# A change to a kernel

A Trainium2 kernel in raw Bass. Each change is traced through the code before it is run; then its result is given, and at the end why.

## The inputs

From the reference program:

~~~python
D_MODEL = 1024
BATCH = 1
SEQ = 512
DEPTH = 1
GRID_W = 64
CTX_LEN = 256
F_GROUPS = 4
F_GROUP_DIM = 128
F_WIDTH = F_GROUPS * F_GROUP_DIM
DN_HEADS = 8
DN_HEAD_DIM = 128
DN_WIDTH = DN_HEADS * DN_HEAD_DIM
DN_CHUNK = 64
SHORT_CONV = 5
N_DIR = 2
N_BRANCH = 2
COL_A = 0
COL_B = COL_A + N_DIR * DN_HEADS
COL_K = COL_B + N_DIR * DN_HEADS
COL_V = COL_K + DN_WIDTH
COL_Q = COL_V + DN_WIDTH
COL_Z = COL_Q + DN_WIDTH
COL_F = COL_Z + DN_WIDTH
COL_G = COL_F + F_WIDTH
IN_COLS = COL_G + N_BRANCH * D_MODEL
PEER_HEADS = 8
PEER_N_KEYS = 128
PEER_EXPERTS = PEER_N_KEYS * PEER_N_KEYS
PEER_KEY_DIM = 256
PEER_TOPK = 16
PEER_TOKEN_BLOCK = 128
N_MOD = 6
DEEPNORM_ALPHA = (2 * DEPTH) ** 0.25
DEEPNORM_BETA = (8 * DEPTH) ** -0.25
LN_EPS = 1e-6
RMS_EPS = 1e-6
L2_EPS = 1e-6
kernel_name = "hybrid_fnet_deltanet_peer_dit_layer"
_drawn_inputs = setup_inputs
def setup_inputs(seed: int = 0) -> dict:
    key = jax.random.key(seed)
    ks = jax.random.split(key, 20)
    def nrm(k, shape, s):
        return jax.random.normal(k, shape, jnp.float32) * s
    dir_shape = (DEPTH, N_DIR, DN_HEADS)
    dt = jnp.exp(jax.random.uniform(ks[9], dir_shape, jnp.float32, math.log(1e-3), math.log(1e-1)))
    return {
        'x': nrm(ks[0], (BATCH, SEQ, D_MODEL), 1.0),
        'c': nrm(ks[1], (BATCH, D_MODEL), 1.0),
        'ctx': nrm(ks[2], (BATCH, CTX_LEN, D_MODEL), 1.0),
        'c_ctx': nrm(ks[3], (D_MODEL,), 1.0),
        'w_ada': nrm(ks[4], (DEPTH, D_MODEL, N_MOD * D_MODEL), 0.5 * D_MODEL ** -0.5),
        'b_ada': nrm(ks[5], (DEPTH, N_MOD * D_MODEL), 0.02),
        'w_in': nrm(ks[6], (DEPTH, D_MODEL, IN_COLS), D_MODEL ** -0.5),
        'conv_w': nrm(ks[7], (DEPTH, SHORT_CONV, 3 * DN_WIDTH), SHORT_CONV ** -0.5),
        'a_log': jnp.log(jax.random.uniform(ks[8], dir_shape, jnp.float32, 1.0, 16.0)),
        'dt_bias': dt + jnp.log(-jnp.expm1(-dt)),
        'dn_norm_w': 1.0 + nrm(ks[10], (DEPTH, DN_HEAD_DIM), 0.02),
        'w_four': nrm(ks[11], (DEPTH, F_WIDTH, D_MODEL), F_WIDTH ** -0.5),
        'w_dn': nrm(ks[12], (DEPTH, DN_WIDTH, D_MODEL), DN_WIDTH ** -0.5),
        'w_out': nrm(ks[13], (DEPTH, D_MODEL, D_MODEL), DEEPNORM_BETA * D_MODEL ** -0.5),
        'ln_g': 1.0 + nrm(ks[14], (DEPTH, 2, D_MODEL), 0.02),
        'ln_b': nrm(ks[15], (DEPTH, 2, D_MODEL), 0.02),
        'peer_w_query': nrm(ks[16], (DEPTH, D_MODEL, PEER_HEADS * PEER_KEY_DIM), D_MODEL ** -0.5),
        'peer_sub_keys': nrm(ks[17], (DEPTH, PEER_HEADS, 2, PEER_N_KEYS, PEER_KEY_DIM // 2),
                             (PEER_KEY_DIM // 2) ** -0.5),
        'peer_u': nrm(ks[18], (DEPTH, PEER_EXPERTS, D_MODEL), D_MODEL ** -0.5),
        'peer_v': nrm(ks[19], (DEPTH, PEER_EXPERTS, D_MODEL), DEEPNORM_BETA * PEER_HEADS ** -0.5),
    }
def setup_inputs(seed=0):
    import zlib
    import numpy as np
    out = dict(_drawn_inputs(seed))
    spreads = {}
    factors = {'ctx': 8.0,
     'c_ctx': 8.0,
     'b_ada': 6.666,
     'a_log': 5.816,
     'dt_bias': 3.064,
     'dn_norm_w': 8.0}
    for name, (base, spread) in spreads.items():
        noise = np.random.default_rng([zlib.crc32(name.encode()), seed]).standard_normal(out[name].shape)
        drawn = base * np.exp(spread * noise) if base else spread * noise
        out[name] = __import__('jax').numpy.asarray(drawn.astype(out[name].dtype))
    for name, factor in factors.items():
        out[name] = (out[name] * factor).astype(out[name].dtype)
    return out
~~~

## The kernel

This version passes the check below. Parts that the changes do not touch are left out, as marked.

~~~python
import math
from contextlib import ExitStack
import numpy as np
import concourse.bass as bass
from concourse import mybir
F32 = mybir.dt.float32
F32R = mybir.dt.float32r
U32 = mybir.dt.uint32
ACT = mybir.ActivationFunctionType
ALU = mybir.AluOpType
AX = mybir.AxisListType
P = 128
D = 1024
KB = D // P
SEQ, CTX, GRID_W = 512, 256, 64
LAT = SEQ // P
# ... lines 17 to 22 left out
TAPS = 5
LEVELS = 7
HB = P // 2
FG = 4
PH, PK, TOPK = 8, 128, 16
ALPHA = 2.0 ** 0.25
LN_EPS = 1e-6
RMS_EPS = 1e-6
L2_EPS = 1e-6
FAR = -1.0e30
GTOK = 64
TK_N = 24
CD_N, CD_EXP = 56, 48
V_LOAD = 8
RADIX = SEQ // P
LINE = 512
N_IT = PK // (2 * V_LOAD) - 1
G_PARTS = 4
G_STORE = (0, 2, 4, 5)
GL_PARTS, GQ_PARTS = 2, 3
FACTOR_PARTS = GL_PARTS + GQ_PARTS
T_HEAD = 0
T_F = T_HEAD + 4 * H
T_FOUR = T_F + FG
T_MERGE = T_FOUR + 4
T_OUT = T_MERGE + 3 * KB
T_QUERY = T_OUT + 2 * KB
T_RAW = T_OUT + 4
U_Q = PH
T_U = T_QUERY + 2 * PH + U_Q
T_V = T_U + PK - U_Q
T_ALL = T_V + PK
DT = SEQ - P
U_CD = (15, 14, 14, 14)
E_LATE = 2
X_CD = U_Q
X_G = X_CD + sum(U_CD)
# ... lines 60 to 66 stand in the diff
XO_BANK = ((2, 3), *V_BANK)
def raw_slot(n):
    return n % 2 if n < T_RAW else n % RAW
def raw_loads(n):
    if n < T_RAW:
        return n // 2 + 1
    return (T_RAW // 2 if n % RAW < 2 else 0) + (n - T_RAW) // RAW + 1
RING = 4
RAW = 4
ADA_FIRST = 2 * KB
ADA_ALL = 6 * KB
ADA_W = 512
ADA_K = 2
C_ID = 0
C_U = C_ID + P
C_NEG = C_U + 2 * P
C_LVL = C_NEG + 2 * P
C_IDH = C_LVL + LEVELS * HB
C_ONE = C_IDH + P
C_IOTA = C_ONE + P
C_DFT = C_IOTA + P
C_SEL = C_DFT + 3 * P
C_ALL = C_SEL + 2
ADA_G = 4
def constants():
    c = np.zeros((P, C_ALL), np.float32)
    r = np.arange(P)
    c[:, C_ID:C_ID + P] = np.eye(P)
    j, i = r[:, None], r[None, :]
    c[:, C_U:C_U + P] = j <= i
    c[:, C_U + P:C_U + 2 * P] = j >= i
    c[:, C_NEG:C_NEG + P] = np.where(j <= i, 0.0, FAR)
    c[:, C_NEG + P:C_NEG + 2 * P] = np.where(j >= i, 0.0, FAR)
    for lv in range(LEVELS):
        s = 1 << lv
# ... lines 102 to 118 left out
def bc(ap, n):
    shape = [int(s) for s in ap.shape]
    return ap.unsqueeze(len(shape)).to_broadcast([*shape, n])
def rep(ap, n):
    shape = [int(s) for s in ap.shape]
    return ap.unsqueeze(1).to_broadcast([shape[0], n, *shape[1:]])
# ... lines 125 to 137 left out
def layer_kernel(nc, A):
    stack = ExitStack()
    with stack:
# ... lines 141 to 144 left out
        bank = [stack.enter_context(nc.psum_tensor(f"bank{i}", [P, 512], F32)) for i in range(2)]
# ... lines 146 to 158 left out
        hole_i = buf.branch()("hole_i", [KB, SEQ])
        lat_hi = buf("lat_hi", [KB, SEQ], F32R)
        hole_j = buf.branch()("hole_j", [KB, SEQ])
# ... lines 162 to 182 left out
        after = buf.branch()
# ... lines 184 to 279 left out
        e_dot = spent("e_dot", [P])
# ... lines 281 to 283 left out
        eidT = after("eidT", [3, DT])
        gu = after("gu", [4, DT])
# ... lines 286 to 305 left out
        gs = after.branch()("gs", [2, P, GTOK])
        gc_dram = nc.dram_tensor("gc_dram", (H, NU * P), F32, kind="Internal").ap()
        g_dram = nc.dram_tensor("g_dram", (DT // GTOK, P, PK, GTOK), F32, kind="Internal").ap()
        x1_dram = nc.dram_tensor("x1_dram", (LAT, P, D), F32, kind="Internal").ap()
        gu_dram = nc.dram_tensor("gu_dram", (PK, P, DT), F32, kind="Internal").ap()
        top = buf.branch()
        top.at = (nc.sbuf_usable_end - 4 * (ROWS + 1) * D) // 32 * 32
        assert max(keys.at, after.at + 4 * 2 * P * GTOK) <= top.at
        after.facing(weights)
        c_hi = after("c_hi", [4, DT], F32R)
        c_lo = after("c_lo", [4, DT], F32R)
        cf = after("cf", [2, DT])
        gl = [m("gl%d" % j, [V_LOAD, DT]) for j, m in enumerate((after, spare))]
        gq = [m("gq%d" % j, [DT // GTOK, V_LOAD, GTOK]) for j, m in enumerate((after, spare))]
# ... lines 320 to 322 left out
        rows = top("rows", [ROWS, D])
# ... lines 324 to 431 left out
        e_free = sem("e_free")
        row_id = sem("row_id")
        row_in = sems("row_in", ROWS // 2)
        row_used = sem("row_used")
# ... lines 436 to 440 left out
        oh_i_done = sem("oh_i_done")
        oh_j_done = sem("oh_j_done")
# ... lines 443 to 471 left out
        def pairs(t, lv, c0, n, p0=0, np_=P):
            s = 1 << lv
            return bass.AP(t[:, :, :, :].tensor, p0 * NDIR * NCH * HB + c0 * HB,
# ... lines 475 to 477 left out
        def per_head(t, h):
            return t[:, bass.ds(h * NU, NU)]
        def one(t, h, u):
            return t[:, bass.ds(h * NU + u, 1)]
# ... lines 482 to 490 left out
        P_KIND = (0, 0, 1, 1, 2)
# ... lines 492 to 505 left out
        def _(sp_):
# ... lines 507 to 560 left out
            with sp_.Fori(0, H - 1) as h:
# ... lines 562 to 575 left out
            with sp_.Fori(2, mid) as i:
# ... lines 577 to 581 left out
            with sp_.Fori(mid, (T_RAW - T_F) // 2) as i:
# ... lines 583 to 596 left out
            with sp_.Fori(1, (PK - U_Q) // 4 - 2) as i:
# ... lines 598 to 600 left out
            def load_gl(q, slot, part):
                n = V_LOAD // GL_PARTS
                own = slice(part * n, (part + 1) * n)
                src = gu_dram.rearrange("(q i) p t -> q p i t", i=V_LOAD)
                sp_.dma_start(gl[slot][:, own, :], src[q, :, own, :]).then_inc(v_full[slot], 16)
            def load_gq(q, slot, part):
                n = DT // GTOK // GQ_PARTS
                own = slice(part * n, (part + 1) * n)
                src = g_dram.rearrange("g j (q i) t -> q j g (i t)", i=V_LOAD)
                sp_.dma_start(gq[slot][:, own, :, :].rearrange("p g i t -> p g (i t)"),
                              src[q, :, own, :]).then_inc(v_full[slot], 16)
# ... lines 612 to 616 left out
            for j in range(2):
                sp_.wait_ge(gs_st[j], DT // GTOK // 2 * G_PARTS * 16)
# ... lines 619 to 647 left out
            with sp_.Fori(1, N_IT) as r_:
# ... lines 649 to 658 left out
        def _(act):
# ... lines 660 to 674 left out
            for k in range(KB):
# ... lines 676 to 679 left out
                nc.scalar.activation(hm[:, k % 2, CTX:], bank[k % 2][:, :], ACT.Identity, bias=mods[:, k, 0:1],
                                     scale=mods[:, KB + k, 0:1]).then_inc(hin_mod, 1)
# ... lines 682 to 698 left out
            def middle_tap(n, o):
# ... lines 700 to 704 left out
                nc.scalar.activation(cv[:, o % 2, 0:size], bank[P_BANK[o]][:, 0:size], ACT.Copy,
                                     scale=cwm[:, P_KIND[o]:P_KIND[o] + 1]).then_inc(center, 1)
# ... lines 707 to 712 left out
            def square_q(n):
                act.wait_ge(sq_sum, n)
                act.wait_ge(silu, n * 5 + 5)
                nc.scalar.activation(sqq[:, :], qT[:, :], ACT.Square, scale=math.sqrt(RMS_EPS * P)).then_inc(sq_done, 1)
# ... lines 717 to 720 left out
            def identity_x(n):
                act.wait_ge(mx_mm, n * 14)
                nc.scalar.copy(Xh[:, :, :, :].rearrange("p d c n -> p (d c) n"), rep(ident_h, NU)).then_inc(id_done, 1)
            def identity_xt(n):
                act.wait_ge(xtt_mm, n * 12)
                act.wait_ge(xt_done, n * 18)
                nc.scalar.copy(XTh[:, :, :, :].rearrange("p d c n -> p (d c) n"), rep(ident_h, NU)).then_inc(id_done, 1)
            def zero_xt():
                nc.scalar.activation(XT[:, :, :, :].rearrange("p d c n -> p (d c) n"), rep(ident, NU), ACT.Copy,
                                     scale=0.0).then_inc(id_done, 1)
# ... lines 731 to 736 left out
            def silu_z(n):
                act.wait_ge(proj, n * 6 + 6)
                nc.scalar.activation(flat3(dn[:, bass.ds(n, 1), :]), bank[P_BANK[Z_LAT]][:, :], ACT.Silu).then_inc(z_done, 1)
# ... lines 740 to 746 left out
            def values(n, chunks, src):
# ... lines 748 to 751 left out
                for i, c in enumerate(chunks):
                    nc.scalar.activation(Vt[:, c, :], src[:, i * P:(i + 1) * P], ACT.Copy,
                                         scale=invr[:, c:c + 1]).then_inc(vev, 1)
            def square_o(h):
                act.wait_ge(o_done, h + 1)
                act.wait_ge(ssqo, h)
                nc.scalar.activation(sqo_t[:, :], bank[2][:, :], ACT.Square, scale=1.0 / math.sqrt(P)).then_inc(sqo, 1)
# ... lines 759 to 839 left out
            with act.Fori(1, H - 1) as h:
# ... lines 841 to 884 left out
            with act.Fori(0, 2) as i:
                for m in range(4):
# ... lines 887 to 892 left out
                    nc.scalar.copy(mg_hi[:, bass.ds(i * 4 + m, 1), :], ma[:, 2:3, :]).then_inc(mgh, 1)
# ... lines 894 to 905 left out
            def modulate(dst, src, k):
                nc.scalar.activation(dst, src, ACT.Identity, bias=mods[:, 3 * KB + k, 0:1],
                                     scale=mods[:, 4 * KB + k, 0:1]).then_inc(hin_mod, 1)
# ... lines 909 to 929 left out
            def act_u(i, per, x):
                act.wait_ge(a_mm, i * per + (x + 1))
                act.wait_ge(gu_st[x % 4], i * (per * 4) + x // 4 * 16 + 16)
                nc.scalar.activation(gu[:, x % 4, :], bank[6 + x % 2][:, 0:DT], ACT.Gelu).then_inc(gelu, 1)
            def act_u_kept(x):
                act.wait_ge(a_mm, x + 1)
                nc.scalar.activation(gl[0][:, x - (PK - V_LOAD), :], bank[6 + x % 2][:, 0:DT],
# ... lines 937 to 939 left out
                act.wait_ge(s_mm, s + 1)
                nc.scalar.copy(sc[:, s % 2, :, :].rearrange("p a b -> p (a b)"), bank[4 + s % 2][:, :]).then_inc(s_ev, 1)
            for i in range(2):
                for j in range(PH):
                    act.wait_ge(q_mm, i * PH + (j + 1))
                    nc.scalar.copy(qq[:, j % RING, :], bank[j % 2][:, :]).then_inc(q_ev, 1)
                    if i + j:
                        keep_scores(i * PH + j - 1)
                    hi_n(T_QUERY + RING + 3 * (j // 2) + j % 2, i, 12)
                    if j % 2:
                        act_u(i, 4, j // 2)
                        hi_n(T_QUERY + RING + 3 * (j // 2) + 2, i, 12)
            keep_scores(2 * PH - 1)
            def keep_experts(b):
                act.wait_ge(e_tr, b)
                nc.scalar.copy(eidT[:, :, b * P - P:b * P],
                               bank[4][:, 0:3 * P].rearrange("p (a b) -> p a b", a=3)).then_inc(e_free, 1)
            def soft(b):
                for j in range(U_CD[b]):
                    if b > 1 and j == E_LATE:
                        keep_experts(b - 1)
                    act_u(0, 0, X_CD + sum(U_CD[:b]) + j)
                    hi_n(T_U + RING + sum(U_CD[:b]) + j)
                    if j == 8:
                        act.wait_ge(cd, b * CD_N + CD_EXP)
                        nc.scalar.activation(bf[5][:, :, :], bf[4][:, :, :], ACT.Exp).then_inc(cd_exp, 1)
            act.wait_ge(s_ev, 2 * PH)
            nc.scalar.copy(bank[5][:, 0:P], iota).then_inc(e_free, 1)
            for b in range(LAT):
                soft(b)
            keep_experts(LAT - 1)
            def store_g(i, j, part):
                n = PK // G_PARTS
                own = slice(part * n, (part + 1) * n)
# ... lines 974 to 979 stand in the diff
                    for z in range(2):
# ... lines 981 to 986 stand in the diff
                    nc.scalar.activation(gu[:, x % 4, :], bank[6 + x % 2][:, 0:DT], ACT.Gelu).then_inc(gelu, 1)
                    n = T_U + x - U_Q + RING
                    act.wait_ge(raw_full[raw_slot(n)], i * (2 * GTOK // 8 // RAW * 16) + raw_loads(n) * 16)
# ... lines 990 to 1000 stand in the diff
            def first_factors():
                own_gu = gu_dram.rearrange("(q i) p t -> q p i t", i=V_LOAD)[0]
                own_g = g_dram.rearrange("g j (q i) t -> q j g (i t)", i=V_LOAD)[0]
                for part in range(GL_PARTS):
                    n = V_LOAD // GL_PARTS
                    own = slice(part * n, (part + 1) * n)
                    act.dma_start(gl[1][:, own, :], own_gu[:, own, :]).then_inc(v_full[1], 16)
                for part in range(GQ_PARTS):
                    n = DT // GTOK // GQ_PARTS
                    own = slice(part * n, (part + 1) * n)
                    act.dma_start(gq[1][:, own, :, :].rearrange("p g i t -> p g (i t)"),
                                  own_g[:, own, :]).then_inc(v_full[1], 16)
            for x in range(X_END, PK):
                if x == PK - V_LOAD:
                    for j in range(2):
                        act.wait_ge(gs_st[j], DT // GTOK // 2 * G_PARTS * 16)
                if x == PK - 4:
                    act.dma_start(gb2[:, 0, :], A["ln"][1].partition_broadcast(P)).then_inc(ld_gb, 16)
                    act.dma_start(gb2[:, 1, :], A["ln"][3].partition_broadcast(P)).then_inc(ld_gb, 16)
                if x < PK - V_LOAD:
                    act_u(0, 0, x)
                else:
                    act_u_kept(x)
                if x == PK - 1:
                    first_factors()
                hi_n(T_U - U_Q + x + RING)
                if x - X_END < G_PARTS:
                    store_g(DT // GTOK // 2 - 1, 1, x - X_END)
                if x >= PK - 4:
                    act_c(0, x - (PK - 4))
            def act_v(i, y):
                act.wait_ge(v_mm, i * 4 + (y + 1))
                act_c(i * 4, y + 4)
                hi_n(T_V + RING + y, i, 4)
            for y in range(4):
                act_v(0, y)
                if y == 0:
                    act.wait_ge(row_used, P)
                    nc.scalar.activation(e_act[:, :], e_dot[:, :], ACT.Gelu).then_inc(dot_act, 1)
            with act.Fori(1, PK // 4 - 1) as i:
                for y in range(4):
                    act_v(i, y)
            for t in range(LAT - 1):
                act.wait_ge(ln_rstd, 2 * LAT + 1 + t + 1)
                if t == LAT - 2:
                    act.wait_ge(ln_rstd, 2 * LAT + 1 + LAT)
                    for i in range(2):
                        nc.scalar.activation(xo[:, t, i * 512:(i + 1) * 512], bank[XO_BANK[t][i]][:, :], ACT.Identity,
                                             bias=shift, scale=rstd[:, t:t + 1]).then_inc(ln_out, 1)
                    break
                for i in range(2):
                    act.wait_ge(ln_gain, 2 * LAT + 2 * t + i + 1)
                    nc.scalar.activation(xo[:, t, i * 512:(i + 1) * 512], bank[XO_BANK[t][i]][:, :], ACT.Copy,
                                         scale=rstd[:, t:t + 1]).then_inc(ln_out, 1)
        @block.gpsimd
        def _(pool):
# ... lines 1057 to 1077 left out
            def normalise(f):
# ... lines 1079 to 1082 left out
                nc.gpsimd.tensor_mul(rst[:, :, :], bc(rno[:, :], P), rep(ones, LAT)).then_inc(rst_done, 1)
# ... lines 1084 to 1087 left out
            def inverse(h, fin):
# ... lines 1089 to 1092 left out
                nc.gpsimd.tensor_mul(kS[:, :].rearrange("p (c n) -> p c n", n=P), kT[:, :].rearrange("p (c n) -> p c n", n=P),
                                     rep(ones, NCH)).then_inc(kd_done, 1)
# ... lines 1095 to 1098 left out
                for d in range(NDIR):
                    nc.gpsimd.tensor_mul(units(Kd)[:, :, d, :, :], Kn[:, :, :].rearrange("p (g c) n -> p g c n", g=NG),
                                         bc(kd_scale[:, :, d, :], P)).then_inc(kd_done, 1)
# ... lines 1102 to 1112 left out
            with pool.Fori(1, H - 1) as h:
# ... lines 1114 to 1122 left out
            with pool.Fori(1, (T_RAW - T_F) // 4 - 1) as i:
# ... lines 1124 to 1131 left out
                pool.wait_ge(hin_hi, 2 * KB + g + 1)
                nc.gpsimd.tensor_sub(lat_lo[:, 2 * g:2 * g + 2, 0:2 * P], h2[:, 2 * g:2 * g + 2, :],
                                     lat_hi[:, 2 * g:2 * g + 2, 0:2 * P].bitcast(F32)).then_inc(part_lo, 1)
            lo(0, T_QUERY - 3, 0)
            root(0, 0)
            lo(1, T_QUERY - 2, 1)
            root(1, 1)
            lo(2, T_QUERY - 1, 2)
            root(2, 0)
            lo(3, T_QUERY, 3)
            root(3, 1)
            root(4, 2)
            lo(0, T_QUERY + 1, 0)
            root(5, 2)
            for g in range(KB // 2):
                early_low(g)
                if g == 1:
                    root(6, 3)
            root(7, 3)
            lo(1, T_QUERY + 2, 1)
            def fetch(q):
                if q == 0:
                    pool.wait_ge(row_id, 1)
                if q >= ROWS and q % 2 == 0:
                    pool.wait_ge(row_used, q - ROWS + 2)
                table = A["peer_u"] if q < P else A["peer_v"]
                nc.gpsimd.indirect_dma_start(rows[:, q % ROWS, :], None, table,
                                             bass.IndirectOffsetOnAxis(ap=e_row[:, q % P:q % P + 1], axis=0)
                                             ).then_inc(row_in[q % ROWS // 2], 16)
            def tile_of(q):
                u = T_U - U_Q + RING + 2
                n = q - ROWS
                if q < ROWS:
                    return u + X_CD + U_CD[0] - 3 + q // 2
# ... lines 1166 to 1172 stand in the diff
            q = 0
            for n in range(T_QUERY + 2, T_ALL):
                if n < T_V + RING:
                    lo(n % RING, n + 1, raw_slot(n))
                while q < 2 * P and tile_of(q) <= n:
                    fetch(q)
                    q += 1
            for q in range(q, 2 * P):
                fetch(q)
            def last_root(t):
                pool.wait_ge(ln_var, 2 * LAT + 1 + t + 1)
                nc.gpsimd.tensor_tensor(rstd[:, t:t + 1], vare[:, t:t + 1], nhalf[:, 0:1], ALU.pow).then_inc(ln_rstd, 1)
            def last_bias(t):
                pool.wait_ge(ld_gb, 64)
                pool.wait_ge(ln_out, NCH + LAT + 2 * t + 2)
                nc.gpsimd.tensor_add(xo[:, t, :], xo[:, t, :], gb2[:, 1, :]).then_inc(ln_bias, 1)
            last_root(0)
            last_bias(0)
            last_root(1)
            last_bias(1)
            last_root(2)
            pool.wait_ge(ln_rstd, 2 * LAT + 1 + LAT - 1)
            nc.gpsimd.tensor_scalar(shift, mv[:, LAT - 2, 0:1], rstd[:, LAT - 2:LAT - 1], -1.0,
                                    ALU.mult, ALU.mult).then_inc(ln_rstd, 1)
            pool.wait_ge(ln_out, NCH + LAT + 2 * (LAT - 2) + 2)
            nc.gpsimd.tensor_mul(xo[:, LAT - 2, :], xo[:, LAT - 2, :], gb2[:, 0, :]).then_inc(ln_bias, 1)
            last_root(3)
            pool.wait_ge(ln_bias, 2 * LAT + LAT - 1)
            last_bias(2)
        @block.vector
        def _(dve):
            steps = [0]
            def link(ins):
                steps[0] += 1
# ... lines 1207 to 1223 left out
            def scales(a, b):
                return nc.vector.scalar_tensor_tensor(
                    mods[:, a:b, :], bank[7][:, 2 * a:2 * b].rearrange("p (a b) -> p a b", b=2), 1.0,
                    bc(b_ada[:, a:b], 2), ALU.add, ALU.add).then_inc(mods_done, 1)
# ... lines 1228 to 1235 left out
            nc.vector.tensor_tensor(mods[:, 0:KB, :], bank[7][:, 0:2 * KB].rearrange("p (a b) -> p a b", b=2),
                                    bc(b_ada[:, 0:KB], 2), ALU.add)
# ... lines 1238 to 1257 left out
            def over_units(t, d):
                return bc(bc(t[:, d * H:(d + 1) * H], NG), 2)
# ... lines 1260 to 1288 left out
            def conv_of(h, o):
# ... lines 1290 to 1293 left out
                def weight(t):
                    return cw[:, t, bass.ds(h + kind * H, 1)]
# ... lines 1296 to 1307 left out
            def middle_weights(n):
                dve.wait_ge(center, n * 5)
                own = cw[:, TAPS // 2, :].rearrange("p (k h) -> p k h", k=3)
                nc.vector.tensor_copy(cwm[:, :].unsqueeze(2), own[:, :, bass.ds(n, 1)]).then_inc(mid_w, 1)
# ... lines 1312 to 1324 left out
            def key_norms(n):
                dve.wait_ge(invr_done, n)
                for c in (2, 3, 4, 5, 0, 1):
                    dve.wait_ge(kk, n * 3 + (1 if c >= CT else 2))
                    nc.vector.scalar_tensor_tensor(kk_diag[:, c, :], key_product(c), 1.0, ident, ALU.mult, ALU.mult,
                                                   accum_out=rk[:, c:c + 1]).then_inc(diag_sum, 1)
# ... lines 1331 to 1346 left out
            def first_masked(n, g):
                dve.wait_ge(lt, (n + 1) * (NG + NCH))
                for z in range(2):
                    nc.vector.tensor_tensor(W[half(z), 3 * g:3 * g + 3, :], Lt[half(z), 3 * g:3 * g + 3, half(z)],
                                            rep(cst[half(z), C_LVL:C_LVL + HB], 3), ALU.mult).then_inc(mask_t, 1)
# ... lines 1352 to 1361 left out
            def attention(h, c):
# ... lines 1363 to 1365 left out
                nc.vector.scalar_tensor_tensor(att[:, g, :, half], rep(bank[1][:, c * P:(c + 1) * P], NDIR),
# ... lines 1367 to 1371 left out
            def gate_output(f):
                dve.wait_ge(z_done, f + 1)
                dve.wait_ge(sqo, f + 1)
                o_h = flat3(dn[:, bass.ds(f, 1), :])
                nc.vector.scalar_tensor_tensor(o_h, bank[2][:, :], nrm_w[:, 0:1], o_h, ALU.mult, ALU.mult).then_inc(out_done, 1)
            def scale_output(f):
                dve.wait_ge(rbc_mm, f + 1)
                dve.wait_ge(out_done, f * 2 + 1)
                o_h = flat3(dn[:, bass.ds(f, 1), :])
                nc.vector.tensor_tensor(o_h, o_h, bank[1][:, :], ALU.mult).then_inc(out_done, 1)
            def modulation(h):
                dve.wait_ge(row_tr, h + 3)
                nc.vector.tensor_tensor(mods[:, bass.ds(h * 4 + ADA_FIRST, 4), :],
                                        bank[6][:, 0:8].rearrange("p (a b) -> p a b", b=2),
                                        bc(b_ada[:, bass.ds(h * 4 + ADA_FIRST, 4)], 2), ALU.add).then_inc(mods_done, 1)
            def inverse(h, fin):
# ... lines 1388 to 1390 left out
                for lv in range(1, LEVELS):
                    level_mask = rep(cst[:, C_LVL + lv * HB:C_LVL + (lv + 1) * HB], 3)
# ... lines 1393 to 1548 left out
            with dve.Fori(1, H - 1) as h:
# ... lines 1550 to 1575 left out
            for i in range(2):
                nc.vector.tensor_tensor(diag[i].rearrange("p (b n) -> p b n", n=P), rep(ident, KB),
                                        bc(mods[:, (2 + 3 * i) * KB:(3 + 3 * i) * KB, 0], P), ALU.mult).then_inc(diag_done, 1)
            dve.wait_ge(f_ev, 3 * FG + KB)
            with dve.Fori(0, 2) as i:
                for m in range(4):
                    dve.wait_ge(sig, i * 8 + (2 * m + 1))
                    nc.vector.tensor_tensor(ma[:, 0, :], sg[:, 0, :], fourT[:, bass.ds(i * 4 + m, 1), :].rearrange("p o n -> p (o n)"),
# ... lines 1584 to 1591 left out
                    nc.vector.tensor_tensor(mg_lo[:, bass.ds(i * 4 + m, 1), :], ma[:, 2:3, :],
                                            mg_hi[:, bass.ds(i * 4 + m, 1), :].bitcast(F32), ALU.subtract).then_inc(mgl, 1)
# ... lines 1594 to 1683 left out
            gain_and_bias(3, n3)
            n3 = second_moments(3)
            low_rows(2)
            normalised(3, n3)
            low_rows(3)
            def turn(count):
                nc.vector.tensor_copy(mark[:, :], ones[:, 0:1]).then_inc(count, 1)
            def top16(src, cut, vals, ids, n, wait, count):
                turn(count)
                for i in range(n):
                    nc.vector.max(vals[i][:, 0:8], src[i]).then_inc(count, 1)
                wait(n + 1)
                turn(count)
                for i in range(n):
                    nc.vector.max_index(ids[i][:, 0:8], vals[i][:, 0:8], src[i]).then_inc(count, 1)
                    nc.vector.match_replace(cut[i], vals[i][:, 0:8], src[i], -3.0e38).then_inc(count, 1)
                wait(3 * n + 2)
                turn(count)
                for i in range(n):
                    nc.vector.max(vals[i][:, 8:16], cut[i]).then_inc(count, 1)
                wait(4 * n + 3)
                turn(count)
                for i in range(n):
                    nc.vector.max_index(ids[i][:, 8:16], vals[i][:, 8:16], cut[i]).then_inc(count, 1)
            with dve.Fori(0, 2 * PH // 4) as it:
                for j in range(4):
                    dve.wait_ge(s_ev, it * 4 + (j + 1))
                    dve.wait_ge(tk_out, it * 8 + 2 * j)
                    top16([sc[:, j % 2, b, :] for b in range(LAT)], [sc2[:, b, :] for b in range(LAT)],
                          [t16[:, j, b, :] for b in range(LAT)], [i16[:, j, b, :] for b in range(LAT)], LAT,
                          lambda n: dve.wait_ge(tk, it * (4 * TK_N) + (TK_N * j + n)), tk)
                    dve.wait_ge(tk, it * (4 * TK_N) + (TK_N * j + TK_N))
                    o = bass.ds(it * 4 + j, 1)
                    nc.vector.tensor_copy(topv[:, o, :, :], t16[:, j:j + 1, :, :]).then_inc(tk_out, 1)
# ... lines 1718 to 1728 stand in the diff
                        first, last = part * DOT_CD // 4, (part + 1) * DOT_CD // 4
                        if b == 1 and part < 2:
                            first, last = (0, 0) if part == 0 else (0, last)
                        for m in range(first, last):
                            dot(0, (b - 1) * DOT_CD + m)
                made = [0]
                def step(ins):
                    made[0] += 1
                    ins.then_inc(cd, 1)
                def synced():
                    dve.wait_ge(cd, b * CD_N + made[0])
                def side(t, s_):
                    v = t[:, :, b:b + 1, :].rearrange("p (h s) o k -> p s h (o k)", s=2)
                    return v[:, s_]
                step(nc.vector.tensor_tensor(cand[:, :, :].rearrange("p h (a c) -> p h a c", a=TOPK),
                                             bc(side(topv, 0), TOPK),
                                             side(topv, 1).unsqueeze(2).to_broadcast([P, PH, TOPK, TOPK]), ALU.add))
                synced()
                block_dots(0)
                base = made[0]
                top16([cand[:, h, :] for h in range(PH)], [cand2[:, h, :] for h in range(PH)],
                      [bs[:, h, :] for h in range(PH)], [bj[:, h, :] for h in range(PH)], PH,
                      lambda n: dve.wait_ge(cd, b * CD_N + (base + n)), cd)
                made[0] += 5 * PH + 4
                synced()
                step(nc.vector.tensor_scalar(bja[:, :, :], bj[:, :, :], 4, None, ALU.logical_shift_right))
                step(nc.vector.tensor_scalar(bjc[:, :, :], bj[:, :, :], 15, None, ALU.bitwise_and))
                step(nc.vector.tensor_tensor(bf[4][:, :, :], bs[:, :, :], bc(bs[:, :, 0], TOPK), ALU.subtract))
                assert made[0] == CD_EXP
                block_dots(1)
                synced()
                step(nc.vector.tensor_copy(bf[0][:, :, :], bja[:, :, :]))
                step(nc.vector.tensor_copy(bf[1][:, :, :], bjc[:, :, :]))
                synced()
                for s_ in range(2):
                    io = iota[:, 0:TOPK].unsqueeze(1).to_broadcast([P, PH * TOPK, TOPK])
                    step(nc.vector.tensor_tensor(hot[s_][:, :, :, :].rearrange("p h k a -> p (h k) a"),
                                                 bc(bf[s_][:, :, :].rearrange("p h k -> p (h k)"), TOPK), io, ALU.is_equal))
                for s_ in range(2):
                    block_dots(2 + s_)
                    synced()
                    step(nc.vector.tensor_tensor(pick[:, :, :, :], hot[s_][:, :, :, :],
                                                 side(topi, s_).unsqueeze(2).to_broadcast([P, PH, TOPK, TOPK]), ALU.mult))
                    synced()
                    if b > 1 and s_ == 0:
                        dve.wait_ge(e_tr, b - 1)
                    nc.vector.tensor_reduce(eidx[:, s_, :].rearrange("p (h k) -> p h k", h=PH), pick[:, :, :, :],
                                            AX.X, ALU.add).then_inc(cd_out, 1)
                    dve.wait_ge(cd_out, b * 3 + (s_ + 1))
                dve.wait_ge(cd_exp, b + 1)
                step(nc.vector.tensor_reduce(bf[6][:, :, 0], bf[5][:, :, :], AX.X, ALU.add))
                synced()
                step(nc.vector.reciprocal(bf[7][:, :, 0], bf[6][:, :, 0]))
                synced()
                weight = e_gate[:, :] if b == 0 else eidx[:, 2, :]
                nc.vector.tensor_tensor(weight.rearrange("p (h k) -> p h k", h=PH), bf[5][:, :, :],
                                        bc(bf[7][:, :, 0], TOPK), ALU.mult).then_inc(cd_out, 1)
                assert made[0] == CD_N
                if b == 0:
                    nc.vector.scalar_tensor_tensor(e_row[:, :], eidx[:, 0, :], float(PK), eidx[:, 1, :], ALU.mult,
                                                   ALU.add).then_inc(row_id, 1)
            for b in range(LAT):
                candidates(b)
            def marks(i, g):
# ... lines 1793 to 1804 stand in the diff
                        dve.wait_ge(g_mm, i * 32 + (g - 1))
                    marks(i, g)
                    for m in range(DOT_T * g // 8, DOT_T * (g + 1) // 8):
                        dot(i, DOT_G + m)
# ... lines 1809 to 1815 stand in the diff
            def coefficients(i, x, first=False):
                slot = x // V_LOAD
                if x % V_LOAD == 0:
                    kept = 0 if slot else GL_PARTS
                    dve.wait_ge(v_full[slot], i * (16 * FACTOR_PARTS) + 16 * (FACTOR_PARTS - kept))
                if first and slot == 0:
                    dve.wait_ge(gelu, PK - V_LOAD + x + 1)
                nc.vector.tensor_tensor(cf[:, x % 2, :].rearrange("p (g t) -> p g t", t=GTOK),
                                        gl[slot][:, x % V_LOAD, :].rearrange("p (g t) -> p g t", t=GTOK),
                                        gq[slot][:, :, x % V_LOAD, :], ALU.mult).then_inc(cf_done, 1)
            def low_parts(i, x):
                dve.wait_ge(ch, i * 16 + (x + 1))
                nc.vector.tensor_sub(c_lo[:, x % 4, :], cf[:, x % 2, :],
                                     c_hi[:, x % 4, :].bitcast(F32)).then_inc(cl, 1)
                dve.wait_ge(cl, i * 16 + (x + 1))
            def low_weights(i, x):
                n = T_V + x
                if x == RING:
                    dve.wait_ge(split_done, i * 16 + n)
                dve.wait_ge(hi_done, i * 16 + (n + 1))
                nc.vector.tensor_sub(w_lo[:, n % RING, :], raw_at(raw_slot(n)),
                                     w_hi[:, n % RING, :].bitcast(F32)).then_inc(split_done, 1)
            def add_row(i, x, first):
                if x % 2 == 0:
                    dve.wait_ge(row_in[x % ROWS // 2], i * 64 + (P // ROWS + x // ROWS + 1) * 32)
                dve.wait_ge(row_used, i * 16 + (P + x))
                weight = e_coef[:, bass.ds(i * 16 + x, 1)]
                if first:
                    nc.vector.tensor_scalar(pair[:, :], rows[:, x % ROWS, :], weight, None, ALU.mult).then_inc(row_used, 1)
                else:
                    nc.vector.scalar_tensor_tensor(pair[:, :], rows[:, x % ROWS, :], weight, pair[:, :], ALU.mult,
                                                   ALU.add).then_inc(row_used, 1)
            for x in range(2):
                coefficients(0, x, True)
            for x in range(4):
# ... lines 1851 to 1867 left out
            with dve.Fori(1, N_IT) as i:
# ... lines 1869 to 1873 left out
            def gated(t, cols):
                for i in cols:
                    xo_bank = bank[XO_BANK[t][i]][:, :]
                    nc.vector.tensor_tensor(xo_bank, xo_bank, g2row[:, i * 512:(i + 1) * 512], ALU.mult).then_inc(xo_gate, 1)
            def with_input(t, cols):
                dve.wait_ge(raw_full[t], raw_loads(T_ALL + t) * 16)
                for i in cols:
# ... lines 1881 to 1884 left out
            def half_sums(t, cols):
                for i in cols:
# ... lines 1887 to 1899 left out
            for x in range(16):
# ... lines 1901 to 1907 left out
                if x == 12:
                    dve.wait_ge(row_used, 2 * P)
# ... lines 1910 to 1941 left out
        def _(pe):
            mm, transpose = nc.tensor.matmul, nc.tensor.transpose
            def ada_part(tile, out, j):
                for i in range(ADA_K):
                    k = ADA_K * j + i
                    own = out[k % ADA_G * 32:k % ADA_G * 32 + 32, :]
                    last = mm(own, cond_s[:, k, :], tile[:, i * ADA_W:(i + 1) * ADA_W], start=k < ADA_G,
# ... lines 1949 to 1970 left out
            def gate_block(k):
                for xh, xl, out, lo_at in ((lat_hi, lat_lo, bank[4][0:32, :], low_in(k)),
                                           (ctx_hi, ctx_lo, bank[5][0:32, 0:CTX], low_in(k) + 1)):
                    pe.wait_ge(hin_lo, lo_at)
                    last = mm3(out, ab_hi[:, k, :], ab_lo[:, k, :], xh[:, k, :], xl[:, k, :], k == 0, k == KB - 1)
                    if k == KB - 1:
                        last.then_inc(gate_mm, 1)
# ... lines 1978 to 1998 left out
            for k in range(4, KB):
                gate_block(k - 4)
                turn_in(k)
            for k in range(4, KB):
                gate_block(k)
# ... lines 2004 to 2396 left out
            def scores_u(x, slot):
                for k in range(KB):
                    last = mm3(bank[6 + x % 2][:, 0:DT], *w_block(slot, k), lat_hi[:, k, P:], lat_lo[:, k, P:],
# ... lines 2400 to 2410 left out
            pe.wait_ge(part_lo, FG + H + KB // 2)
            for i in range(2):
                for j in range(PH):
                    n = 3 * (j // 2) + j % 2
                    pe.wait_ge(split_done, i * 12 + (T_QUERY + n + 1))
                    pe.wait_ge(q_ev, i * PH + max(j - 1, 0))
                    if i + j == 0:
                        last = first_query()
                    else:
                        for k in range(KB):
                            last = mm3(bank[j % 2][:, :], *w_block(n % RING, k), lat_hi[:, k, :], lat_lo[:, k, :],
                                       k == 0, k == KB - 1)
                    last.then_inc(q_mm, 1)
                    if i + j:
                        score_set(i * PH + j - 1)
                    if j % 2:
                        pe.wait_ge(split_done, i * 12 + (T_QUERY + n + 2))
                        pe.wait_ge(gelu, i * 4 + max(j // 2 - 1, 0))
                        scores_u(j // 2, (n + 1) % RING)
            score_set(2 * PH - 1)
            def turned_experts(b):
                pe.wait_ge(cd_out, b * 3 + 3)
                pe.wait_ge(e_free, b)
                for r_ in range(3):
                    last = transpose(bank[4][:, r_ * P:(r_ + 1) * P], eidx[:, r_, :], ident)
                last.then_inc(e_tr, 1)
            for j in range(U_CD[0]):
                pe_u(0, X_CD + j)
            for b in range(1, LAT):
                for j in range(U_CD[b]):
                    if b > 1 and j == E_LATE:
                        turned_experts(b - 1)
                    if b == LAT - 1 and j == U_CD[b] - 1:
                        turned_experts(b)
                    pe_u(0, X_CD + sum(U_CD[:b]) + j)
# ... lines 2446 to 2453 stand in the diff
                            last = mm(bank[z][:, v * P:(v + 1) * P], hole_j[:, 4 * z + v, 0:P], hole_i[:, 4 * z + v, 0:P],
                                      start=True, stop=True)
                        last.then_inc(g_mm, 1)
                    pe_u(i * 4, X_G + w)
            for x in range(X_END, PK):
                pe_u(0, x)
            def values_of(t, y, start, stop, cols=range(2)):
                own = slice(t * P, (t + 1) * P)
                parts = ((c_hi, w_hi), (c_hi, w_lo), (c_lo, w_hi))
                for n, (c_, w_) in enumerate(parts):
                    for e in cols:
                        last = mm(bank[V_BANK[t][e]][:, :], c_[:, y % 4, own], w_[:, y % RING, e * 512:(e + 1) * 512],
                                  start=start and n == 0, stop=stop and n == 2)
                return last
            def pe_v(i, y, start):
                pe.wait_ge(split_done, i + (T_V + y + 1))
                pe.wait_ge(cl, i + (y + 1))
                for t in range(DT // P):
                    if t == DT // P - 1 and start:
                        pe.wait_ge(gelu, PK)
                    last = values_of(t, y, start, False)
                last.then_inc(v_mm, 1)
            pe.wait_ge(g_ev, DT // 4)
            for y in range(4):
                pe_v(0, y, y == 0)
            with pe.Fori(1, PK // 4 - 1) as i:
                for y in range(4):
                    pe_v(i * 4, y, False)
            for t in range(DT // P - 1):
                for y in range(PK - 4, PK):
                    if t == 0:
                        pe.wait_ge(split_done, T_V + y + 1)
                        pe.wait_ge(cl, y + 1)
                    last = values_of(t, y, False, y == PK - 1)
                last.then_inc(v_fin, 1)
            for e in range(2):
                for y in range(PK - 4, PK):
                    last = values_of(DT // P - 1, y, False, y == PK - 1, [e])
# ... lines 2492 to 2547 left out
~~~

## The check

Each version is built for the chip and then run in the instruction-level simulator with its race detector on. The run must end, and the outputs must be finite and agree with the reference within bounds. A version can fail by a data race, a semaphore race, a deadlock, NaN or inf, wrong values, a read of memory that it has not written, or a refusal by the build. The simulator fills memory that was never written with NaN and refuses most reads of bytes that still belong to an earlier tile.

## Change 1, to the kernel above

~~~diff
--- before.py
+++ after.py
@@ -60,7 +60,7 @@
 X_END = X_G + DT // 8
 ROWS = 8
 DOT_CD = 11
-DOT_T = 6
+DOT_T = 7
 DOT_G = (LAT - 1) * DOT_CD
 DOT_END = DOT_G + DOT_T * (DT // 32)
 V_BANK = ((0, 1), (4, 5), (6, 7))
@@ -974,6 +974,12 @@
                 if part == 0:
                     act.wait_ge(g_ev, i * (2 * GTOK // 4) + (j + 1) * (GTOK // 4))
                 act.dma_start(g_dram[i * 2 + j, :, own, :], gs[:, j, own, :]).then_inc(gs_st[j], 16)
+            def gate_marks(g):
+                act.wait_ge(oh_i_done, 2 * g + 1)
+                for v in range(4):
+                    mark_ = hole_j[:, 4 * (g % 2) + v, 0:P]
+                    last = nc.scalar.activation(mark_, mark_, ACT.Copy, scale=eidT[:, 2, 4 * g + v:4 * g + v + 1])
+                last.then_inc(oh_j_done, 1)
             def gate_block(i, j, first):
                 act.wait_ge(gs_st[j], i * (16 * G_PARTS))
                 for w in range(GTOK // 8):
@@ -981,6 +987,9 @@
                         act.wait_ge(g_mm, i * (2 * GTOK // 4) + (j * GTOK // 4 + 2 * w + z + 1))
                         nc.scalar.copy(gs[:, j, :, 8 * w + 4 * z:8 * w + 4 * z + 4],
                                        bank[z][:, :].rearrange("p (t i) -> p i t", t=4)).then_inc(g_ev, 1)
+                    for g in range(2 * (8 * (2 * i + j) + w + 1), 2 * (8 * (2 * i + j) + w + 2)):
+                        if g < DT // 4:
+                            gate_marks(g)
                     x = X_G + j * (GTOK // 8) + w
                     act.wait_ge(a_mm, i * (2 * GTOK // 8) + (x + 1))
                     act.wait_ge(gu_st[x % 4], i * (4 * GTOK // 4 // 2) * 2 + x // 4 * 16 + 16)
@@ -990,11 +999,12 @@
                     nc.scalar.copy(w_hi[:, n % RING, :], raw_at(raw_slot(n))).then_inc(hi_done, 1)
                     if w in G_STORE and not (first and j == 0):
                         store_g(i if j else i - 1, 1 - j, G_STORE.index(w))
-            for j in range(2):
-                gate_block(0, j, True)
-            with act.Fori(1, DT // GTOK // 2) as i:
+            act.wait_ge(e_free, LAT)
+            for g in range(2):
+                gate_marks(g)
+            for i in range(DT // GTOK // 2):
                 for j in range(2):
-                    gate_block(i, j, False)
+                    gate_block(i, j, i == 0)
             def act_c(i, y):
                 act.wait_ge(cf_done, i + (y + 1))
                 nc.scalar.copy(c_hi[:, y % 4, :], cf[:, y % 2, :]).then_inc(ch, 1)
@@ -1166,7 +1176,7 @@
                 if n < DOT_G:
                     return u + X_CD + U_CD[0] + 2 + n * U_CD[1] // DOT_CD
                 if n < DOT_END:
-                    return u + X_G + (n - DOT_G) * 4 // DOT_T
+                    return u + X_G - 1 + (n - DOT_G) * 4 // DOT_T
                 if n < P:
                     return u + X_END + (n - DOT_END) * (PK - X_END) // (P - DOT_END)
                 return T_V + n - P + RING + 1
@@ -1718,11 +1728,12 @@
                     nc.vector.tensor_copy(topi[:, o, :, :], i16[:, j:j + 1, :, :]).then_inc(tk_out, 1)
             dve.wait_ge(tk_out, 4 * PH)
             def dot(i, q):
+                q += i * (4 * DOT_T)
                 if q % 2 == 0:
-                    dve.wait_ge(row_in[q % ROWS // 2], i * (4 * DOT_T * 4) + (q // ROWS + 1) * 32)
+                    dve.wait_ge(row_in[q % ROWS // 2], (q // ROWS + 1) * 32)
                 row = rows[:, q % ROWS, :]
                 nc.vector.scalar_tensor_tensor(row, row, 1.0, pair[:, :], ALU.mult, ALU.mult,
-                                               accum_out=e_dot[:, bass.ds(i * (4 * DOT_T) + q, 1)]).then_inc(row_used, 1)
+                                               accum_out=e_dot[:, q:q + 1]).then_inc(row_used, 1)
             def candidates(b):
                 def block_dots(part):
                     if b:
@@ -1793,12 +1804,9 @@
                 z = g % 2
                 own = slice(4 * z, 4 * z + 4)
                 cols = bass.ds(i * 128 + 4 * g, 4)
-                nc.vector.tensor_tensor(hole_i[:, own, 0:P], rep(bank[5][:, 0:P], 4), bc(eidT[:, 0, cols], P),
-                                        ALU.is_equal).then_inc(oh_i_done, 1)
-                for v in range(4):
-                    col = bass.ds(i * 128 + (4 * g + v), 1)
-                    nc.vector.tensor_scalar(hole_j[:, 4 * z + v, 0:P], bank[5][:, 0:P], eidT[:, 1, col], eidT[:, 2, col],
-                                            ALU.is_equal, ALU.mult).then_inc(oh_j_done, 1)
+                for hole, half_ in ((hole_j, 1), (hole_i, 0)):
+                    nc.vector.tensor_tensor(hole[:, own, 0:P], rep(bank[5][:, 0:P], 4), bc(eidT[:, half_, cols], P),
+                                            ALU.is_equal).then_inc(oh_i_done, 1)
             def token_block(i, first):
                 for g in range(32):
                     if g >= 2 or not first:
@@ -1809,7 +1817,7 @@
             dve.wait_ge(e_free, 2)
             token_block(0, True)
             dve.wait_ge(e_free, LAT)
-            with dve.Fori(1, DT // P) as i:
+            for i in range(1, DT // P):
                 token_block(i, False)
             for q in range(DOT_END, P - 4):
                 dot(0, q)
@@ -2446,8 +2454,8 @@
             with pe.Fori(0, DT // 32) as i:
                 for w in range(4):
                     for z in range(2):
-                        pe.wait_ge(oh_i_done, i * 8 + (2 * w + z + 1))
-                        pe.wait_ge(oh_j_done, i * 32 + (8 * w + 4 * z + 4))
+                        pe.wait_ge(oh_i_done, i * 16 + 2 * (2 * w + z + 1))
+                        pe.wait_ge(oh_j_done, i * 8 + (2 * w + z + 1))
                         if z == 0:
                             pe.wait_ge(g_ev, i * 8 + 2 * w)
                         for v in range(4):
~~~

### Trace

1. Hunks in order.
 - `DOT_T` 6→7: with `DOT_G` = 33, `DOT_END` goes from 105 to 33 + 7·12 = 117.
 - ACT gains `gate_marks(g)`, which scales `hole_j` in place by `eidT[:, 2, …]`, waits on `oh_i_done` and increments `oh_j_done` once per g.
 - `gate_block` calls it for the next two g.
 - ACT waits `e_free` ≥ LAT and runs `gate_marks(0)` and `gate_marks(1)`; its `Fori` is unrolled in Python.
 - Pool's `tile_of` middle branch moves one tile earlier and uses the new slope.
 - DVE's `dot` folds i into q with plain integers.
 - DVE `marks` issues `hole_j` then `hole_i`, both incrementing `oh_i_done`; the gate multiply leaves.
 - DVE's token `Fori` is unrolled.
 - PE waits become `i * 16 + 2 * (2 * w + z + 1)` on `oh_i_done` and `i * 8 + (2 * w + z + 1)` on `oh_j_done`.

2. Counts. For global g, DVE leaves `oh_i_done` at 2g+1 after `hole_j` and 2g+2 after `hole_i`. ACT waits 2g+1. PE waits 2(g+1) and `oh_j_done` ≥ g+1. At g=0: 1, then 2 and 1. At g=37 (i=4, w=2, z=1): PE waits 64+12 = 76 and 38, which match. At g=95: 192 and 96. ACT issues marks 0 and 1, then 2(W+1) and 2(W+1)+1 for W = 8(2i+j)+w, guarded by `if g < DT // 4`, so exactly 96. Each semaphore has one incrementing engine.

3. Is `hole_j` ordered among three engines? DVE writes slot half g%2 only after `dve.wait_ge(g_mm, i * 32 + (g - 1))`, so PE has finished g-2, and PE had itself waited for ACT's g-2. ACT writes after `oh_i_done` ≥ 2g+1, thus after that DVE write. PE reads after `oh_j_done` ≥ g+1. Three of the four activations carry no increment; the Trainium skill states the ScalarE queue is strict FIFO, which speaks of the queue. They are like operations on equal shapes, and the fourth carries the increment at its completion. DVE code already has the same form at `mods[:, 0:KB, :]`, though what follows is left out. This rests on in-order completion within one engine and stays a small residue.

4. Operands. `ACT.Copy` with a `[P, 1]` scale matches the documented pointer operand. `mark_` is a `[P, 128]` fp32 SBUF tile, with source and destination identical, so nothing partially overlaps. The value is 1.0 or 0.0 times the gate, as the old `is_equal, mult` gave. `eidT` row 2 is written by `keep_experts` on ACT. `e_free` is 1 from iota plus keeps 1, 2 and 3, hence 4 = LAT, and `act.wait_ge(e_free, LAT)` follows `keep_experts(LAT - 1)`. The write is complete before the scale is read. Only DVE touches `bank[5]` here, so no new bank pair arises.

5. Could ACT, DVE and PE form a cycle? At step W, ACT needs `g_mm` 2W+2, copies, then needs DVE marks 2W+2 and 2W+3, which need `g_mm` 2W+1 and 2W+2. Both are met. PE's step W+1 needs `g_ev` 2W+2 and those marks, all issued by ACT before its `a_mm` wait at W. This ring closes cleanly, apart from the dots that stand between marks on DVE.

6. Dots: marks(2W+3) follows the dots of g ≤ 2W+2, so m < 7(2W+3)//8 and q = 33+m. An even q also needs q+1 fetched. Let n_0 be the tile ACT converts at W=0, T_U − U_Q + RING + X_G. Then `u + X_G - 1` is n_0+1. A row fetched after `lo` of tile n_0+W' needs ACT's `hi` of step W', so W' must be below W.
 - W=0: q ≤ 34, pair 35: tile n_0−4.
 - W=2: q ≤ 38, pair 39: 31·14//11 = 39, tile n_0+1, W'=1.
 - W=4: q ≤ 41; q=40 gets 40, tile n_0+2; `tile_of(41)` is n_0+1, lower than its predecessor, but the while loop takes q in order, so both come at W'=2.
 - W=6: q ≤ 45: 1+16//7 = 3.
 - W=46: m < 83, q ≤ 115: 1+74·4//7 = 43.
 In general W' is at most about W−2 after the start. This ring stays open.

7. Can Pool block in the other direction? `fetch` of even q waits `row_used` ≥ q−6. At tile n_0+2 it issues rows 40 to 44; row 44 needs dots through 37, m=4, done at g=5. ACT's `hi` at W=2 already needed marks(7), so DVE is past g=6. A middle trip: q=80 is at n_0+1+22 and needs dot 73, m=40, at g=46; ACT at W=23 already needed marks(49). So `pool.wait_ge(row_used, q - ROWS + 2)` closes no cycle here.

8. Unrolled `dot`: i=1 starts at q=61, i=2 at 89, and the last is 33+56+27 = 116. The old per-block `row_in` scaling would not fit 28 rows, since 28 % 8 = 4, but the new wait uses absolute `q // ROWS + 1`. Row 117 is odd; its pair was awaited at 116. DVE then runs 117 to 123.

9. The tail. Past `DOT_END` the slope is (n−117)·15//11. Row 130 needs 124 dots, which DVE runs before `coefficients`. Row 132 is now fetched at u+X_END+9 = T_V, formerly at 19·15//23 = 12, T_V+3. It waits `row_used` ≥ 126, that is dots 124 and 125, and holds back `lo(T_V+1)`. All peer-u tiles are below T_V, so PE's `pe_u`, gelu, the `g_dram` stores and `coefficients(0, 0..5)` do not need it, and `pe_v(0, 0)` needs only split T_V+1. Dots 124 to 127 stand in lines left out. They must precede ACT's `row_used` ≥ P after `act_v(0, 0)`. If they stood behind `low_weights(0, 4)`, which waits `split_done` T_V+4, a cycle would follow; their place cannot be seen.

10. Unrolled ACT: `gate_block(i, j, i == 0)` uses the same formulas with integers. i=0 keeps `first`; at i=2 `gs_st` is awaited at 128 and `raw_full` at +128. `store_g(i if j else i - 1, …)` addresses blocks 0 to 4, and block 5 is stored after X_END. No removed loop carried a unique wait.

11. Weighing. No fault is certain in the printed lines. The riskiest new access is ACT's in-place scaling of `hole_j` between DVE and PE, closed by `act.wait_ge(oh_i_done, 2 * g + 1)` and PE's `oh_j_done` wait. The remaining doubt is the earlier fetch of row 132 against unseen tail lines, a deadlock if it bites. The forecast is that the version passes.

Verdict before the run: it passes the check (chance of passing: 80 in 100).

### Result

The version passed the check. It also gave the right result on a Trainium2 chip.

## Why change 1 passed

A near version failed with a data race:

~~~text
RaceCondition: Single-core race (core 0)
WRITE(rows_204) without proper synchronization with prior op WRITE(rows_204) which is DVE instruction #2087, but this WRITE is only synchronized with DVE instructions through #2085. The current op is SDMA packets on SWDGE queue 0 (qPoolDynamic) engines 0,1,2,3,4,5,6,7,8,9,10,11,12,13,14,15 (#65 on engine 0).
[cut]
~~~

From that version to this one:

~~~diff
--- before.py
+++ after.py
@@ -1177,5 +1177,5 @@
                     return u + X_CD + U_CD[0] + 2 + n * U_CD[1] // DOT_CD
                 if n < DOT_END:
-                    return u + X_G + (n - DOT_G) * 4 // DOT_T
+                    return u + X_G - 1 + (n - DOT_G) * 4 // DOT_T
                 if n < P:
                     return u + X_END + (n - DOT_END) * (PK - X_END) // (P - DOT_END)
@@ -1729,9 +1729,10 @@
             dve.wait_ge(tk_out, 4 * PH)
             def dot(i, q):
+                q += i * (4 * DOT_T)
                 if q % 2 == 0:
-                    dve.wait_ge(row_in[q % ROWS // 2], i * (4 * DOT_T * 4) + (q // ROWS + 1) * 32)
+                    dve.wait_ge(row_in[q % ROWS // 2], (q // ROWS + 1) * 32)
                 row = rows[:, q % ROWS, :]
                 nc.vector.scalar_tensor_tensor(row, row, 1.0, pair[:, :], ALU.mult, ALU.mult,
-                                               accum_out=e_dot[:, bass.ds(i * (4 * DOT_T) + q, 1)]).then_inc(row_used, 1)
+                                               accum_out=e_dot[:, q:q + 1]).then_inc(row_used, 1)
             def candidates(b):
                 def block_dots(part):
@@ -1817,5 +1818,5 @@
             token_block(0, True)
             dve.wait_ge(e_free, LAT)
-            with dve.Fori(1, DT // P) as i:
+            for i in range(1, DT // P):
                 token_block(i, False)
             for q in range(DOT_END, P - 4):
~~~

The weakest place is the row ring. With `DOT_T = 7` a token block takes 4·7 = 28 rows, and 28 % 8 = 4 (24 before: 0). `rows[:, q % ROWS, :]` names the right slot only if q already holds the block's offset; `q += i * (4 * DOT_T)` does that, with i an integer of `for i in range(1, DT // P)`.

The near version, inside a `Fori`, added the offset to the `e_dot` column and a scaled one to the `row_in` count, but not to the slot. Its first dot of i=1 is row 61 but uses slot 33 % 8 = 1, not 5. Row 65 is fetched into slot 1. Pool's `row_used` wait for pair 64/65 is 58, dots through 57, so nothing orders dot 61 before that write.

The message names no rows. The pair is likely dot 61 and row 65: without the -1, row 65 is issued at the tile of ACT's W=15, after `gate_marks(33)`, which waits 67, the `hole_j` mark. After that mark come the `hole_i` mark and then dot 61, which fits #2085 and #2087, assuming Pool's unseen `lo` follows ACT's conversion. Here dot 61 uses slot 5, and slot 1's last reader, dot 57, is covered by the wait of 58. The rule, a fetch waits for its slot's last reader, comes from code and message.

The trace in hindsight. Step 8 decided it ("28 % 8 = 4"), though it drew only the `row_in` count, not the wrong slot. The tiles of steps 6 and 7 recount as written: u is n_0−63, so rows 35, 39 and 40 fall at n_0−4, n_0+1 and n_0+2, and rows 40 to 44 are issued at n_0+2. Step 9 rested on left-out lines for dots 124 to 127; the pass settles that no deadlock follows there. Step 3's doubt about three activations without an increment also raised no fault, in the simulator or on the chip.

To carry over. When a change alters how many ring rows a loop trip consumes, check that count modulo the ring size, and that slot index, load wait and accumulator column all use the same absolute row.
